# A change to a kernel

A Trainium2 kernel in raw Bass. Each change is traced through the code before it is run; then its result is given, and at the end why.

## The inputs

From the reference program:

~~~python
D_MODEL = 1024
BATCH = 1
SEQ = 2048
DEPTH = 2
DEC_BATCH = 1
DEC_SEQ = 64
PAST_LEN = 1024
CHUNK = 64
N_MIXERS = 2
E_A = D_MODEL
CONV_W = 31
CONV_STATE = CONV_W - 1
E_B = 2 * D_MODEL
H_B = 8
DH_B = E_B // H_B
SGU_CHUNK = 128
EPS = 1e-6
N_A = (DEPTH + 1) // 2
N_B = DEPTH // 2
kernel_name = "chunk_causal_conformer_gmlp_hybrid_step"
_drawn_inputs = setup_inputs
def setup_inputs(seed: int = 0) -> dict:
    key = jax.random.key(seed)
    ks = jax.random.split(key, 20)
    f32 = jnp.float32
    n = jax.random.normal
    return {
        "x_prompt": n(ks[0], (BATCH, SEQ, D_MODEL), f32),
        "x_sample": n(ks[1], (DEC_BATCH, DEC_SEQ, D_MODEL), f32),
        "state_conv": n(ks[2], (N_A, DEC_BATCH, CONV_STATE, E_A), f32) * 0.5,
        "pre_norm_g": 1.0 + 0.02 * n(ks[3], (DEPTH, D_MODEL), f32),
        "post_norm_g": 1.0 + 0.02 * n(ks[4], (DEPTH, D_MODEL), f32),
        "a_w_in": n(ks[5], (N_A, D_MODEL, 3 * E_A), f32) * D_MODEL ** -0.5,
        "a_conv_w": n(ks[6], (N_A, CONV_W, E_A), f32) * CONV_W ** -0.5,
        "a_conv_b": 0.02 * n(ks[7], (N_A, E_A), f32),
        "a_ln_g": 1.0 + 0.02 * n(ks[8], (N_A, E_A), f32),
        "a_ln_b": 0.02 * n(ks[9], (N_A, E_A), f32),
        "a_w_out": n(ks[10], (N_A, E_A, D_MODEL), f32) * E_A ** -0.5,
        "b_w_in": n(ks[11], (N_B, D_MODEL, 3 * E_B), f32) * D_MODEL ** -0.5,
        "b_ln_g": 1.0 + 0.02 * n(ks[12], (N_B, E_B), f32),
        "b_ln_b": 0.02 * n(ks[13], (N_B, E_B), f32),
        "b_w_s": n(ks[14], (N_B, H_B, SGU_CHUNK, SGU_CHUNK), f32) * SGU_CHUNK ** -0.5,
        "b_s_bias": 1.0 + 0.02 * n(ks[15], (N_B, H_B, SGU_CHUNK), f32),
        "b_w_out": n(ks[16], (N_B, E_B, D_MODEL), f32) * E_B ** -0.5,
    }
def setup_inputs(seed=0):
    import zlib
    import numpy as np
    out = dict(_drawn_inputs(seed))
    spreads = {}
    factors = {'post_norm_g': 2.692,
     'a_ln_g': 2.868,
     'a_ln_b': 3.126,
     'b_ln_g': 2.904,
     'b_ln_b': 2.776,
     'b_s_bias': 6.014}
    for name, (base, spread) in spreads.items():
        noise = np.random.default_rng([zlib.crc32(name.encode()), seed]).standard_normal(out[name].shape)
        drawn = base * np.exp(spread * noise) if base else spread * noise
        out[name] = __import__('jax').numpy.asarray(drawn.astype(out[name].dtype))
    for name, factor in factors.items():
        out[name] = (out[name] * factor).astype(out[name].dtype)
    return out
~~~

## The kernel

This version passes the check below. Parts that the changes do not touch are left out, as marked.

~~~python
from contextlib import ExitStack
import concourse.bass as bass
from concourse import mybir
P = 128
D = 1024
EA = 1024
EB = 2048
N_PROMPT, N_SAMPLE = 2048, 64
NT = N_PROMPT + N_SAMPLE
TAPS = 31
EVEN, ODD = 16, 15
HIST = TAPS - 1
GROUPS = 8
KD = D // P
KB = EB // P
JA = EA // P
NTILES = 17
# ... lines 18 to 35 left out
NG = (1, 2)
GW = tuple(t // n for t, n in zip(TH, NG))
# ... lines 38 to 42 left out
SPLITS = (slice(0, 2), slice(2, 5), "B22", "T4")
# ... lines 44 to 51 left out
def rows(t):
    return N_SAMPLE if t == NTILES - 1 else P
# ... lines 54 to 70 left out
def build(nc, x, x_t, wa_in, wa_out, wb_v, wb_uz, wb_out, hist, conv_w, chan_par, pre_g, post_g, b_gb, ws_t, s_bias,
          consts, y_out, conv_out, v_out):
# ... lines 73 to 77 left out
    y_d = nc.dram_tensor("y_scratch", [NTILES, P, KD, P], fp32).ap()
    zs_d = nc.dram_tensor("silu_z_scratch", [NTILES, P, KD, P], fp32).ap()
    x1_d = nc.dram_tensor("x1_scratch", [NT, D], fp32).ap()
    v_d = nc.dram_tensor("v_scratch", [NT, EB], fp32).ap()
    s_d = nc.dram_tensor("s_scratch", [NTILES, P, KB, P], fp32).ap()
    ctx = ExitStack()
    with ctx:
# ... lines 85 to 97 left out
        def sem(name):
            return ctx.enter_context(nc.semaphore(name))
# ... lines 100 to 103 left out
        ss1 = g("ss1", [P, NTILES])
        rn1 = g("rn1", [P, NTILES])
        half_neg = g("half_neg", [P, NTILES])
# ... lines 107 to 116 left out
        r27 = g("r27", [P, 2])
        ss_end = g("ss_end", [P, 1])
        vbs = g("vbs", [P, len(TILES[1]), NQ, 6])
        vmv = g("vmv", [P, NTILES, 2])
        vrs = g("vrs", [P, NTILES])
# ... lines 122 to 133 left out
        Woh = r("Woh", [P, KD, D], f32r)
        wo_at = r.at
        Wol = r("Wol", [P, KD, D], f32r)
        rawo = Region(wo_at, r2_at)("rawo", [P, KD, D])
# ... lines 138 to 152 left out
        for i, (at, end) in enumerate(((r1_at, r2_at), (r2_at, c_at))):
            r = Region(at, end)
            Wbh.append(r(f"Wbh{i}", [P, KD, D], f32r))
            at = r.at
            Wbl.append(r(f"Wbl{i}", [P, KD, D], f32r))
            rawb.append(Region(at, end)(f"rawb{i}", [P, KD, D]))
# ... lines 159 to 168 left out
        xt = [r(f"xt{i}", [P, D]) for i in range(2)] + [rc(f"xt{i}", [P, D]) for i in range(2, 6)]
        xn = [r(f"xn{i}", [P, D]) for i in range(2)]
        xc = [Region(m_at + 8192 + 4096 * i, top)(f"xc{i}", [P, KD, P]) for i in range(2)]
        gpre = r("gpre", [P, D])
# ... lines 173 to 182 left out
        unread = [Region(r2_at + KD * WIDTH[1] * 4 + 4 * D * i, c_at)(f"unread{i}", [P, D]) for i in range(8)]
# ... lines 184 to 186 left out
        for h in range(2):
# ... lines 188 to 197 left out
            o.xn = [r(f"xo{h}{i}", [P, D]) for i in range(2)]
            r = Region(w_at, e_at)
            o.sh.append(r(f"sh{h}1", [P, KD, P], f32r))
            o.x1 = [r(f"x1{h}{i}", [P, D]) for i in range(2)]
            o.t = r(f"to{h}", [P, D])
            if h == 1:
                r = Region(m_at + 3 * KD * P * 4, w_at)
            o.gpost = r(f"gpa{h}", [P, D])
            o.gpre = r(f"gpb{h}", [P, D])
# ... lines 207 to 236 left out
        for h, sums in enumerate(((("S1", r1_at, r1_at + 8192), ("S2", r1_at + 32768, r1_at + 40960),
# ... lines 238 to 241 left out
            for i in range(2):
                for k in range(2):
                    part = (slice(None), slice(k * KH, (k + 1) * KH), slice(i * TH[h], (i + 1) * TH[h]))
# ... lines 245 to 251 left out
        all_k = slice(0, KH)
        SR = [{"S1": [(all_k, at(r1_at + 8192, "S1r0", [P, KH, TH[0]])[:, :, :])],
# ... lines 254 to 256 left out
              {"S1": [(all_k, at(r1_at, "S1r1", [P, KH, TH[1]])[:, :, :])],
               "S2": [(all_k, at(r1_at + 32768, "S2r1", [P, KH, TH[1]])[:, :, :])],
               "S3": [(slice(0, 3), at(r1_at + 41472, "S3ra", [P, 3, TH[1]])[:, :, :]),
                      (slice(3, 4), at(m_at + 10240, "S3rb", [P, 1, TH[1]])[:, :, :])],
# ... lines 261 to 265 left out
        t7b = at(r2_at + 65536, "t7b", [P, D])
# ... lines 267 to 270 left out
        x7 = [at(o, f"x7{i}", [P, D]) for i, o in enumerate((w_at + 16384, w_at + 20480))]
        t7, gpb = at(e_at, "t7", [P, D]), at(e_at + 4096, "gpb", [P, D])
        raw_ahead = [at(e_at + 4096 * i, f"rawa{i}", [P, D]) for i in range(2)]
# ... lines 274 to 276 left out
        PS = ctx.enter_context(nc.psum_tensor("PS", [P, 8, 512], fp32))
        def banks(b, n=2):
            return PS[:, b:b + n, :].rearrange("p b n -> p (b n)")
# ... lines 280 to 300 left out
        o_nr, o_nrm, o_sil, o_sz, o_sh, o_sl, o_main, o_row = (sem(f"o_{n}") for n in
            ("nr", "nrm", "sil", "sz", "sh", "sl", "main", "row"))
        o_sq, o_r2, o_pm, o_post = (sem(f"o_{n}") for n in ("sq", "r2", "pm", "post"))
# ... lines 304 to 314 left out
        u_ldv, u_gb, u_sub, u_vn, u_vom, u_vo, u_add, u_mix, u_mev, u_sst, u_vst = (sem(f"u_{n}") for n in
            ("ldv", "gb", "sub", "vn", "vom", "vo", "add", "mix", "mev", "sst", "vst"))
        q_raw, q_sum, q_copy, q_add, q_s, q_shi, q_slo = (sem(f"q_{n}") for n in
            ("raw", "sum", "copy", "add", "s", "shi", "slo"))
        b_hi, b_lo, b_g = sem("b_hi"), sem("b_lo"), sem("b_g")
        b_lds = [sem(f"b_lds{i}") for i in range(3)]
        b_end = sem("b_end")
# ... lines 322 to 403 left out
        def q_cols(h, part, sub):
            c0 = TH[h] * part + GW[h] * (sub % NG[h])
            return slice(c0, c0 + GW[h])
# ... lines 407 to 437 left out
        def rows_of(dram, t):
            return dram[t * P:t * P + rows(t), :]
        def tiled(dram, h, j):
            full = dram[TILES[h][0]:TILES[h][0] + 8, :, j, :].rearrange("t p n -> p t n")
            return full, dram[NTILES - 1, :, j, 0:N_SAMPLE]
        def oi(t):
            return t if t < 8 else t + 8
        def bi(t):
            return t + 8 if t < 8 else t + NTILES
        def x_loads(slot):
            return sum(1 for t in range(NTILES) if x_slot(t) == slot)
# ... lines 449 to 460 left out
        def s7_before(t):
            return bi(max(u for u in TILES[half_of(t)] if u < t and S7_SLOTS[u] == S7_SLOTS[t])) + 1
# ... lines 463 to 465 left out
        TAIL = NTILES - 1
        def low_half(t):
            return slice(rows(t), 2 * rows(t))
        def b_tile(t):
            return {NTILES - 2: NTILES - 1, NTILES - 1: NTILES - 2}.get(t, t)
        def b_rows(t):
            return rows(b_tile(t))
        def b_pair(t):
            return (0, 4, 2)[(t - TILES[half_of(t)][0]) % 3]
# ... lines 475 to 478 left out
        def _(sp):
            def x_load(t):
# ... lines 481 to 484 left out
                sp.dma_start(xt[x_slot(t)][0:rows(t), :], rows_of(x, t)).then_inc(n1_ld[x_slot(t)], 16)
# ... lines 486 to 515 left out
            def o_load_y(t):
                h = half_of(t)
                if t == TILES[h][0]:
                    sp.wait_ge(a_yst, c_stored(JA * (h + 1) - 1))
                    if h == 0:
                        sp.wait_ge(n1_lo, NTILES)
# ... lines 522 to 525 left out
            def o_load_z(t):
# ... lines 527 to 533 left out
                if t >= TILES[h][0] + 2:
                    sp.wait_ge(o_main, oi(t) - 1)
                sp.dma_start(ob[h].zb[t % 2][:, :, 0:rows(t)], zs_d[t, :, :, 0:rows(t)]).then_inc(o_ldz[t % 2], 16)
            def o_load_x(t):
# ... lines 538 to 541 left out
                sp.dma_start(ob[h].x1[t % 2][0:rows(t), :], rows_of(x, t)).then_inc(o_ldx[t % 2], 16)
            def o_loads(h):
# ... lines 544 to 548 left out
                else:
                    sp.wait_ge(o_main, bi(7) + 1)
                sp.dma_start(ob[h].gpost[:, :], post_g[0:1, :].to_broadcast([P, D])).then_inc(o_g, 16)
                o_load_x(first)
                sp.dma_start(ob[h].gpre[:, :], pre_g[1:2, :].to_broadcast([P, D])).then_inc(o_g2, 16)
# ... lines 554 to 563 left out
            def v_load(h, q):
                s = NQ * h + q
                for k in range(KD):
                    if q == 0 and k % 2 == 0:
                        sp.wait_ge(o_row, 4 * h + k // 2 + 1)
                    if k == 0 and q == 1:
                        sp.wait_ge(o_main, oi(TILES[h][-1]) + 1)
# ... lines 571 to 608 left out
            def vt_load(h, j):
                c0, first = slice(j * P, (j + 1) * P), TILES[h][0]
# ... lines 611 to 635 left out
                if h == 1 and k == 0:
                    sp.wait_ge(u_mm, q_mm(h, "M5", last))
                if h == 1 and k == 6:
                    sp.wait_ge(u_mm, q_mm(h, "M4", last))
                    sp.wait_ge(u_mu, q_gated(h, 1, KB - 1))
                sp.dma_start(b_raw(h, i), wb_out[k * P:(k + 1) * P, :]).then_inc(w_raw[k], 16)
            def s_load(t, part=1):
                h, i = half_of(t), t - TILES[half_of(t)][0]
                ks, done = slice(0, KB), s7_landed(t)[0]
                if in_parts(t) and part == 0:
                    ks = slice(0, EARLY)
                    sp.wait_ge(u_sst, 16 * KB * h + 16 * (h + 1) * EARLY)
                    if t == 1:
                        sp.wait_ge(a_yst, c_stored(NBLK - 1))
                    else:
                        sp.wait_ge(u_mm, q_mm(h, "M6" if i else "M7", SUBS[h] - 1))
                if in_parts(t) and part == 1:
                    ks, done = slice(EARLY, KB), b_ldp
                    sp.wait_ge(u_sst, u_stored(h))
                if i == 2:
                    sp.wait_ge(u_mev, KB * (h + 1))
                    if h == 1:
                        sp.wait_ge(u_vst, 16 * KB)
                if i >= 3:
                    sp.wait_ge(o_main, s7_before(t))
                sp.dma_start(st7[s7_slot(t)][:, ks, 0:b_rows(t)], s_d[b_tile(t), :, ks, 0:b_rows(t)]).then_inc(done, 16)
            def b_load_x(t):
                if t >= 2:
                    sp.wait_ge(b_st[t % 2], 16 * (t // 2))
                sp.dma_start(x7[t % 2][0:b_rows(t), :], rows_of(x1_d, b_tile(t))).then_inc(n1_ld[t % 2], 16)
            def q_stage(h):
                vt_load(h, 0)
                if h == 0:
                    sp.wait_ge(q_slo, s_split(h, "S3"))
                    sbb_load(h)
                for j in range(KB):
                    if j + 1 < KB:
                        for b in ("B12", "B22", "B11", "B21"):
                            q_load(h, b, j + 1)
                        vt_load(h, j + 1)
                    if h == 0:
                        for part in range(3):
                            c_loads(("U", j, part))
            def b_stage(h):
                first, n = TILES[h][0], len(TILES[h])
                if h == 1:
                    wb_load(h, 0)
                s_load(first, 0)
                s_load(first + 1, 0)
                if h == 0:
                    for i in AHEAD:
                        wb_load(h, i)
                for i in range(h, AHEAD[0]):
                    wb_load(h, i)
                if h == 1:
                    for i in AHEAD:
                        wb_load(h, i)
                for i in range(AHEAD[-1] + 1, KB):
                    wb_load(h, i)
                s_load(first, 1)
                s_load(first + 1, 1)
                s_load(first + 2)
                sp.wait_ge(b_lo, KB * h + AHEAD[-1] + 1)
                sp.dma_start(gpb[:, :], post_g[1:2, :].to_broadcast([P, D])).then_inc(b_g, 16)
                b_load_x(first)
                b_load_x(first + 1)
                for i in range(n):
                    for t in s7_next(h, i):
                        s_load(t)
                    if i + 2 < n:
                        b_load_x(first + i + 2)
                    if h == 0 and i == 3:
                        sp.wait_ge(o_main, bi(3) + 1)
                        o_load_y(8)
                        o_load_z(8)
                        o_load_y(9)
                        o_load_y(10)
                if h == 0:
                    for k in range(KD):
# ... lines 715 to 723 stand in the diff
            for t in range(1, 3):
                x_load(t)
            a_load(0)
            for t in range(3, 5):
                x_load(t)
            a_load(1)
            x_load(5)
            a_load(2)
            for t in range(6, 8):
                x_load(t)
            sp.dma_start(par[:, :], chan_par).then_inc(ld_filters, 16)
            sp.dma_start(c_d[:, :, HIST + N_PROMPT:2 * HIST + N_PROMPT], hist).then_inc(ld_hist, 16)
            for t in range(8, 10):
                x_load(t)
                x_turned(t)
            sp.wait_ge(n1_sc, 6)
            sp.dma_start(cw[:, :, :], conv_w).then_inc(ld_filters, 16)
            x_load(10)
            x_load(11)
            x_turned(10)
            for n in range(2 * UNITS_A):
                if n >= 3 and 12 + n < NTILES:
                    x_load(12 + n)
                if n + 3 < 2 * UNITS_A:
                    a_load(n + 3)
                if n < 3:
                    x_load(12 + n)
                if n == 2:
                    c_load(0)
                for t in X_TURNED.get(n, ()):
                    x_turned(t)
                c_loads(("A", n))
                if 25 <= n < 25 + KD:
                    wo_load(0, n - 25)
                if n == 41:
                    o_load_y(0)
                    o_load_z(0)
                    o_load_y(1)
                    o_load_y(2)
            o_loads(0)
            v_stage(0)
            q_stage(0)
            b_stage(0)
            o_loads(1)
            v_stage(1)
            q_stage(1)
            b_stage(1)
        @block.gpsimd
        def _(pool):
            eps_sums = [0]
            def add_eps(src):
                nc.gpsimd.tensor_scalar(src, src, EPS, None, ALU.add).then_inc(p_eps, 1)
                eps_sums[0] += 1
                pool.wait_ge(p_eps, eps_sums[0])
            def rsqrt(src, dst, n, done):
                add_eps(src[0:n])
                nc.gpsimd.tensor_tensor(dst[0:n], src[0:n], half_neg[0:n, 0:1], ALU.pow).then_inc(done, 1)
            def a_low(n):
                pool.wait_ge(a_hi, n + 1)
                pool.wait_ge(a_lo, n)
                nc.gpsimd.tensor_tensor(kp(Wl[n % 3]), kp(raw[n % 3]), kp(Wh[n % 3]).bitcast(fp32), ALU.subtract)\
                    .then_inc(a_lo, 1)
            def a_low_added(n):
                pool.wait_ge(a_hi, a_turned(n))
                nc.gpsimd.dma_start(kp(Wl[n % 3]), wa_in[n % UNITS_A, :, :], accum_op=ALU.add).then_inc(a_lot[n % 3], 16)
            def n1_rsqrt(t):
                pool.wait_ge(n1_sq, t + 1)
                s = slice(t, t + 1)
                rsqrt(ss1[:, s], rn1[:, s], rows(t), n1_r)
            def c_store(b):
                h, j = b // JA, b % JA
                pool.wait_ge(a_prod, a_count(UNITS_A * h + 3 * j + 1, NCH[h] - 1))
                c0 = HIST + ORG[h]
                nc.gpsimd.dma_start(c_d[j, :, c0:c0 + 1024], cs[:, 0:1024]).then_inc(a_cst, 16)
                if h == 1:
                    nc.gpsimd.dma_start(c_d[j, :, PADDED - N_SAMPLE:PADDED], cs[:, 1024:1088]).then_inc(a_cst, 16)
            def z_store(b):
                h, j = b // JA, b % JA
# ... lines 802 to 817 left out
            def o_step(h, i):
                first, n = TILES[h][0], len(TILES[h])
                if 0 <= i - 1 < n:
                    t = first + i - 1
                    pool.wait_ge(o_sq, oi(t) + 1)
# ... lines 823 to 825 left out
                if 0 <= i - 1 < n:
# ... lines 827 to 829 left out
                    nc.gpsimd.dma_start(rows_of(x1_d, t), ob[h].x1[t % 2][0:rows(t), :]).then_inc(o_st[t % 2], 16)
                if h == 0 and 0 <= i < n:
                    y_stores(("O", i))
            def v_stage(h):
# ... lines 834 to 843 left out
                s = slice(first, first + n)
# ... lines 845 to 852 left out
            def q_add_ahead(h, b, j):
# ... lines 854 to 859 left out
                else:
# ... lines 861 to 863 left out
                    one_in, two_in, op = "T3", "B11", ALU.add
# ... lines 865 to 883 left out
            def b_end_rsqrt(t):
                n, s = b_rows(t), slice(t % 2, t % 2 + 1)
                add_eps(ss7[0:n, s])
                pool.wait_ge(o_sq, bi(t) + 2)
                nc.gpsimd.tensor_tensor(ss7[0:n, s], ss7[0:n, s], ss_end[0:n, :], ALU.add).then_inc(p_sum, 1)
                pool.wait_ge(p_sum, 1)
                nc.gpsimd.tensor_tensor(r27[0:n, s], ss7[0:n, s], half_neg[0:n, 0:1], ALU.pow).then_inc(o_r2, 1)
# ... lines 891 to 896 left out
            def b_stage(h):
                for i, t in enumerate(TILES[h]):
                    pool.wait_ge(o_sq, bi(t) + 1)
                    if t == NTILES - 1:
                        b_end_rsqrt(t)
                        continue
                    rsqrt(ss7[:, t % 2:t % 2 + 1], r27[:, t % 2:t % 2 + 1], b_rows(t), o_r2)
                    pool.wait_ge(o_post, bi(t) + 1)
                    nc.gpsimd.dma_start(rows_of(y_out, b_tile(t)), x7[t % 2][0:b_rows(t), :]).then_inc(b_st[t % 2], 16)
# ... lines 906 to 917 left out
            for n in range(2 * UNITS_A):
                h, j, m = unit_a(n)
                for i in (2 * n, 2 * n + 1):
                    if 9 + i < NTILES:
# ... lines 922 to 943 left out
            for s in range(2):
                pool.wait_ge(b_st[s], 16 * len(range(s, NTILES - 1, 2)))
        @block.scalar
        def _(act):
            def square_mean(out, src, acc_out, done):
                nc.scalar.activation(out, src, ACT.Square, scale=D ** -0.5, accum_out=acc_out).then_inc(done, 1)
# ... lines 950 to 968 left out
            def a_chunk(n, c):
# ... lines 970 to 974 left out
                if m == 0:
# ... lines 976 to 978 left out
                    nc.scalar.activation(cs[:, c0:c0 + w], PS[:, p % A_BANKS, 0:w], ACT.Sigmoid).then_inc(a_sig, 1)
                if m == 2:
# ... lines 981 to 983 left out
                    nc.scalar.activation(zc[:, c0:c0 + w], PS[:, p % A_BANKS, 0:w], ACT.Silu).then_inc(a_zs, 1)
# ... lines 985 to 1002 left out
            def o_square(t):
                h, n, s = half_of(t), rows(t), t % 2
                act.wait_ge(o_main, oi(t) + 1)
# ... lines 1006 to 1013 left out
                square_mean(ob[h].xn[s][0:n, :], banks(2 * s)[0:n, :], ss3[0:n, s:s + 1], o_sq)
            def n2_square(t):
                h, n, s = half_of(t), rows(t), t % 2
                act.wait_ge(o_post, oi(t) + 1)
                square_mean(ob[h].xn[s][0:n, :], ob[h].x1[s][0:n, :], ss2[0:n, s:s + 1], n2_sq)
            def o_high(t):
                o, n, s = ob[half_of(t)], rows(t), t % 2
                act.wait_ge(o_sz, t + 1)
                if t >= TILES[half_of(t)][0] + 2:
                    act.wait_ge(o_main, oi(t) - 1)
# ... lines 1024 to 1050 left out
            def v_stage(h):
# ... lines 1052 to 1062 left out
                for q in range(NQ):
                    for i in range(n):
# ... lines 1065 to 1080 left out
                        if first + i == TAIL:
                            nc.scalar.activation(vb[u % 5][0:m, :], PS[low_half(TAIL), v_bank(h, q, i), :], ACT.Copy)\
                                .then_inc(t_copy, 1)
                            act.wait_ge(t_sum, q + 2)
                        nc.scalar.activation(vb[u % 5][0:m, :], PS[0:m, v_bank(h, q, i), :], ACT.Gelu).then_inc(v_gel, 1)
# ... lines 1086 to 1114 left out
            def s_high(h, n, parts=None):
# ... lines 1116 to 1119 left out
                for ks, raw in SR[h][n][parts or slice(None)]:
                    nc.scalar.activation(QAh[h][n][:, ks, :], raw, ACT.Copy).then_inc(q_shi, 1)
            def copy_ab(h, sub):
# ... lines 1123 to 1127 left out
                nc.scalar.activation(PS[:, 1 + sub % 2, 0:GW[h]], PS[:, 0, 0:GW[h]], ACT.Copy).then_inc(q_copy, 1)
            def copy_bc(h, sub):
# ... lines 1130 to 1134 left out
                nc.scalar.activation(PS[:, 3, 0:GW[h]], PS[:, 1 + sub % 2, 0:GW[h]], ACT.Copy).then_inc(q_copy, 1)
            def copy_m7(h, sub):
# ... lines 1137 to 1139 left out
                nc.scalar.activation(m7[h][sub % 2][:, :], PS[:, 4, 0:GW[h]], ACT.Copy).then_inc(q_copy, 1)
            def gelu_11(h, sub):
# ... lines 1142 to 1147 left out
                nc.scalar.activation(gu[h][:, q_cols(h, 0, sub)], PS[:, 0, 0:GW[h]], ACT.Gelu).then_inc(u_gel, 1)
# ... lines 1149 to 1156 left out
            def silu_12(h, sub):
# ... lines 1158 to 1165 left out
                nc.scalar.activation(sz[:, q_cols(h, 0, sub)], PS[:, 3, 0:GW[h]], ACT.Silu).then_inc(u_silu, 1)
            def q_stage(h):
# ... lines 1168 to 1170 left out
                s_high(h, "S3", slice(0, 1))
                if h == 0:
                    copy_ab(h, 0)
                if h == 1:
                    s_high(h, "S3", slice(1, 2))
# ... lines 1176 to 1231 left out
            def t_high(t, part=1):
                h, i = half_of(t), t - TILES[half_of(t)][0]
                ks = slice(0, KB)
                if in_parts(t) and part == 0:
                    ks = slice(0, EARLY)
                    if i == 0:
                        act.wait_ge(u_mm, q_mm(h, ("M5", "M2")[h], SUBS[h] - 1))
                if in_parts(t) and part == 1:
                    ks = slice(EARLY, KB)
# ... lines 1241 to 1243 left out
                if i >= 3:
                    act.wait_ge(o_main, s7_before(t))
                n, s = b_rows(t), s7_slot(t)
                nc.scalar.activation(s7h[s][:, ks, 0:n], st7[s][:, ks, 0:n], ACT.Copy).then_inc(b_sh, 1)
            def b_square(t):
                act.wait_ge(o_main, bi(t) + 1)
                if t > TILES[half_of(t)][0]:
                    act.wait_ge(o_sq, bi(t))
                if t > TILES[half_of(t)][0] + 1:
                    act.wait_ge(o_r2, bi(t) - 1)
                n, s, b = b_rows(t), t % 2, b_pair(t)
                if b_tile(t) == TAIL:
                    nc.scalar.activation(t7b[0:n, :], banks(b)[low_half(TAIL), :], ACT.Copy).then_inc(t_copy, 1)
                    act.wait_ge(t_sum, NQ + 2)
                square_mean(t7b[0:n, :], banks(b)[0:n, :], ss7[0:n, s:s + 1], o_sq)
            def b_end_squares(t):
                n, s, b = b_rows(t), t % 2, b_pair(t)
                act.wait_ge(o_main, bi(t) + 1)
                act.wait_ge(o_sq, bi(t))
                act.wait_ge(o_r2, bi(t) - 1)
                square_mean(t7b[0:n, 0:512], PS[0:n, b, :], ss7[0:n, s:s + 1], o_sq)
                act.wait_ge(o_main, bi(t) + 2)
                square_mean(t7b[0:n, 512:D], PS[0:n, b + 1, :], ss_end[0:n, :], o_sq)
            def b_stage(h):
# ... lines 1268 to 1273 left out
                for i in range(n):
                    t = first + i
                    if t == NTILES - 1:
# ... lines 1277 to 1323 left out
        def _(dve):
            def split_low(out, full, hi, done):
                nc.vector.tensor_tensor(out, full, hi.bitcast(fp32), ALU.subtract).then_inc(done, 1)
            def n1_scale(t):
# ... lines 1328 to 1333 left out
                nc.vector.scalar_tensor_tensor(out=xn[s][0:n, :], in0=xt[x_slot(t)][0:n, :], scalar=rn1[0:n, t:t + 1],
                                               in1=factors[0:n, :], op0=ALU.mult, op1=ALU.mult).then_inc(n1_sc, 1)
            def n1_scale_turned(t):
# ... lines 1337 to 1339 left out
                for k in range(KD):
                    last = nc.vector.scalar_tensor_tensor(out=xc[s][:, k, 0:n], in0=xc[s][:, k, 0:n],
                                                          scalar=par[:, P_PRE + k:P_PRE + k + 1],
                                                          in1=PS[:, 6 + s, 0:n], op0=ALU.mult, op1=ALU.mult)
# ... lines 1344 to 1357 left out
            def conv_step(b, k):
# ... lines 1359 to 1363 left out
                def filtered(out, first, src, w, start):
                    if start:
                        return nc.vector.tensor_scalar(out, src, w, None, ALU.mult)
                    return nc.vector.scalar_tensor_tensor(out=out, in0=src, scalar=w, in1=first, op0=ALU.mult, op1=ALU.add)
                if k == 0:
# ... lines 1369 to 1371 left out
                    ins = nc.vector.tensor_tensor(pair[:, 0:m + ODD], taken(1, m + ODD), taken(2, m + ODD), ALU.add)
# ... lines 1373 to 1380 left out
                if k == AT_Y0:
                    if b >= 1:
                        dve.wait_ge(a_yst, c_stored(b - 1))
                    ins = nc.vector.scalar_tensor_tensor(out=yc[:, 0:2 * m:2], in0=acc[:, 0:m], scalar=bias, in1=q1,
                                                         op0=ALU.add, op1=ALU.add)
                if k == AT_OVER:
                    ins = nc.vector.scalar_tensor_tensor(out=over[:, 0:m], in0=acc[:, 1:m + 1], scalar=bias, in1=q1,
                                                         op0=ALU.subtract, op1=ALU.add)
                if k >= AT_BOTH:
# ... lines 1390 to 1392 left out
                    ins = nc.vector.scalar_tensor_tensor(out=out, in0=pair[:, i:i + m], scalar=w, in1=over[:, 0:m],
                                                         op0=ALU.mult, op1=ALU.subtract if i == 0 else ALU.add)
# ... lines 1395 to 1400 left out
            def a_chunk(n, c):
# ... lines 1402 to 1413 left out
                if m == 1:
                    dve.wait_ge(a_sig, a_count(n - 1, c))
                    dve.wait_ge(a_mm, p + 1)
                    nc.vector.tensor_tensor(cs[:, c0:c0 + w], PS[:, p % A_BANKS, 0:w], cs[:, c0:c0 + w], ALU.mult)\
# ... lines 1418 to 1422 left out
            def o_normal(t):
# ... lines 1424 to 1426 left out
                nc.vector.tensor_tensor(b, b, bc(PS[:, 7, 0:n], n), ALU.mult).then_inc(o_nr, 1)
                dve.wait_ge(o_nr, t + 1)
                nc.vector.tensor_tensor(b, b, bc(PS[:, 7, n:2 * n], n), ALU.subtract).then_inc(o_nrm, 1)
            def o_stats(t, half):
                n = rows(t)
                dve.wait_ge(o_ytr, 2 * t + half + 1)
                nc.vector.bn_stats(bst[0:n, half, :], PS[0:n, 6, :]).then_inc(o_bn, 1)
# ... lines 1434 to 1436 left out
            def o_mean(t):
                n, s = rows(t), slice(t % 2, t % 2 + 1)
                dve.wait_ge(o_rs, t + 1)
                nc.vector.tensor_tensor(rm3[0:n, s], mv[0:n, t % 2, 0:1], rs3[0:n, s], ALU.mult).then_inc(o_rm, 1)
            def tail_sum(out, low, count):
                dve.wait_ge(t_copy, count)
                nc.vector.tensor_tensor(out, out, low, ALU.add).then_inc(t_sum, 1)
            def o_gain(t):
# ... lines 1445 to 1447 left out
                dve.wait_ge(o_sq, oi(t) + 1)
                nc.vector.tensor_tensor(ob[h].t[0:n, :], banks(2 * s)[0:n, :], ob[h].gpost[0:n, :], ALU.mult)\
                    .then_inc(o_pm, 1)
            def o_post_norm(t):
                o, n, s = ob[half_of(t)], rows(t), t % 2
                dve.wait_ge(o_r2, oi(t) + 1)
                dve.wait_ge(o_pm, oi(t) + 1)
                dve.wait_ge(o_ldx[s], 16 * (t // 2 + 1))
                nc.vector.scalar_tensor_tensor(out=o.x1[s][0:n, :], in0=o.t[0:n, :], scalar=r23[0:n, s:s + 1],
                                               in1=o.x1[s][0:n, :], op0=ALU.mult, op1=ALU.add).then_inc(o_post, 1)
            def o_gate(t):
# ... lines 1459 to 1462 left out
                nc.vector.tensor_tensor(b, o.yb[y_slot(t)][:, :, 0:n], b, ALU.mult).then_inc(o_sz, 1)
            def n2_scale(t):
# ... lines 1465 to 1469 left out
                nc.vector.scalar_tensor_tensor(out=o.xn[s][0:n, :], in0=o.x1[s][0:n, :], scalar=rn2[0:n, s:s + 1],
                                               in1=o.gpre[0:n, :], op0=ALU.mult, op1=ALU.mult).then_inc(n2_sc, 1)
# ... lines 1472 to 1515 left out
            def v_stage(h):
# ... lines 1517 to 1533 left out
                for q in range(NQ):
                    for i in range(n):
# ... lines 1536 to 1546 left out
                        if t == TAIL:
                            tail_sum(PS[0:m, v_bank(h, q, i), :], vb[u % 5][0:m, :], q + 2)
# ... lines 1549 to 1555 left out
            def v_norm(j):
                parts = ((P, slice(0, 8), slice(8, 16), 8), (N_SAMPLE, slice(8, 9), slice(16, 17), 1))
# ... lines 1558 to 1565 left out
                for n, ts, of, k in parts:
                    b = vt[0:n, ts, :]
                    nc.vector.tensor_tensor(b, b, vrs[0:n, of].unsqueeze(2).to_broadcast([n, k, P]), ALU.mult)\
# ... lines 1569 to 1573 left out
                nc.vector.tensor_tensor(vo[:, :], vt[0:N_SAMPLE, 8, :], gb[:, 0, :], ALU.mult).then_inc(u_vom, 1)
                dve.wait_ge(u_vom, j + 1)
                nc.vector.tensor_tensor(vo[:, :], vo[:, :], gb[:, 1, :], ALU.add).then_inc(u_vo, 1)
# ... lines 1577 to 1581 left out
            def u_add_bias(h, j):
# ... lines 1583 to 1587 left out
                nc.vector.scalar_tensor_tensor(out=addj[:, :], in0=rsb[:, j // 2, :],
                                               scalar=par[:, P_BB + j:P_BB + j + 1], in1=sbb[:, j // 2, :],
                                               op0=ALU.mult, op1=ALU.add).then_inc(u_add, 1)
            def u_mixed(h, j):
# ... lines 1592 to 1596 left out
                if h == 1:
                    nc.vector.scalar_tensor_tensor(out=m6[:, 1024:1088], in0=PS[:, 5, 0:N_SAMPLE], scalar=g1,
                                                   in1=addj[:, 0:N_SAMPLE], op0=ALU.mult, op1=ALU.add)
                nc.vector.scalar_tensor_tensor(
                    out=m6[:, 0:1024].rearrange("p (a n) -> p a n", n=P),
                    in0=banks(b).rearrange("p (a n) -> p a n", n=P), scalar=g1,
                    in1=addj[:, :].unsqueeze(1).to_broadcast([P, 8, P]), op0=ALU.mult, op1=ALU.add).then_inc(u_mev, 1)
            def q_add_up(h, b, j):
# ... lines 1605 to 1610 left out
                if b == "T2":
# ... lines 1612 to 1615 left out
                    one_in, two_in, op = "T3", "B11", ALU.add
# ... lines 1617 to 1636 left out
            def s_add(h, step):
                n = step[0:2]
                first = {"S1a": ("A21h", "A22h", ALU.add), "S2a": ("S1", "A11h", ALU.subtract),
                         "S3a": ("A11h", "A21h", ALU.subtract), "S4a": ("A12h", "S2h", ALU.subtract)}
                more = {"S1b": ("A21l", ALU.add), "S1c": ("A22l", ALU.add), "S2b": ("A11l", ALU.subtract),
                        "S3b": ("A11l", ALU.add), "S3c": ("A21l", ALU.subtract), "S4b": ("A12l", ALU.add),
# ... lines 1643 to 1714 left out
            def add_22(h, sub):
# ... lines 1716 to 1722 left out
                nc.vector.tensor_tensor(sz[:, q_cols(h, 1, sub)], PS[:, 3, 0:GW[h]], m7[h][sub % 2][:, :], ALU.add)\
                    .then_inc(q_add, 1)
            def add_21(h, sub):
# ... lines 1726 to 1729 left out
                nc.vector.tensor_tensor(gu[h][:, q_cols(h, 1, sub)], PS[:, 1 + sub % 2, 0:GW[h]], m7[h][sub % 2][:, :],
                                        ALU.add).then_inc(q_add, 1)
            def q_gate_u(h, part, j):
                c = slice(part * TH[h], (part + 1) * TH[h])
                dve.wait_ge(u_gel, q_gel(h, ("C11", "C21")[part], q_last(h, j)))
                dve.wait_ge(u_mev, KB * h + j + 1)
                nc.vector.tensor_tensor(m6[:, c], m6[:, c], gu[h][:, c], ALU.mult).then_inc(u_mu, 1)
            def q_gate_z(h, j):
                dve.wait_ge(u_silu, q_silu(h, "C12", q_last(h, j)))
                dve.wait_ge(u_mu, q_gated(h, 1, j))
                c = slice(0, WIDTH[h])
                nc.vector.tensor_tensor(m6[:, c], m6[:, c], sz[:, c], ALU.mult).then_inc(u_mz, 1)
            def q_stage(h):
                first, last = TILES[h][0], SUBS[h] - 1
                s_low(h, "S3")
                if h == 0:
                    s_add(h, "S4a")
                    dve.wait_ge(v_rs, 1)
                    nc.vector.scalar_tensor_tensor(out=vneg[:, :], in0=vmv[:, 0:8, 0], scalar=-1.0, in1=vrs[:, 0:8],
                                                   op0=ALU.mult, op1=ALU.mult).then_inc(v_neg, 1)
# ... lines 1750 to 1752 left out
                    s_add(h, "S4b")
                u_sums(h)
                if h == 0:
                    q_low(h, "B22", 0)
                    q_low(h, "T4", 0)
                    q_add_up(h, "T3", 1)
                    q_add_up(h, "T2", 1)
                    q_low(h, SPLITS[0], 1)
                    s_add(h, "S4c")
                s_low(h, "S4")
                if h == 1:
                    q_low(h, "B22", 0)
                    q_low(h, "T4", 0)
                for j in range(KB):
                    if j > 0:
                        p = q_last(h, j - 1)
                        if h == 1:
                            u_mixed(h, j - 1)
                        add_22(h, p)
                        q_add_up(h, "T1", j)
                        q_add_up(h, "T4", j)
                        if h == 0:
                            u_mixed(h, j - 1)
                        q_low(h, SPLITS[1], j)
                        q_gate_u(h, 0, j - 1)
                    fill(("U", j, 0) if h == 0 else None)
                    fill(("U", j, 1) if h == 0 else None)
                    if j > 0:
                        add_21(h, p)
                        q_low(h, "B22", j)
                        q_low(h, "T4", j)
                    if h == 0:
                        u_add_bias(h, j)
                        if 0 < j < KB - 1:
                            q_low(h, SPLITS[0], j + 1)
                    if j > 0:
                        q_gate_u(h, 1, j - 1)
                        q_gate_z(h, j - 1)
                    fill(("U", j, 2) if h == 0 else None)
                    if h == 1:
                        add_22(h, 2 * j)
                        v_norm(j)
                        u_add_bias(h, j)
                        add_21(h, 2 * j)
                        if j + 1 < KB:
                            q_low(h, SPLITS[0], j + 1)
                if h == 1:
                    b_low(h, 0)
                add_22(h, last)
                if h == 0:
                    t_low(first + 1, 0)
                t_low(first, 0)
                if h == 0:
                    b_low(h, 0)
                    b_low(h, 1)
                u_mixed(h, KB - 1)
                for i in range(1 if h == 1 else 2, 4):
                    b_low(h, i)
                if h == 1:
                    t_low(first + 1, 0)
                q_gate_u(h, 0, KB - 1)
                add_21(h, last)
                q_gate_u(h, 1, KB - 1)
                q_gate_z(h, KB - 1)
            def b_low(h, i):
                k = K_ORDER[h][i]
                dve.wait_ge(b_hi, KB * h + i + 1)
                split_low(Wbl[k // 8][:, k % 8, :], b_raw(h, i), Wbh[k // 8][:, k % 8, :], b_lo)
            def t_low(t, part=1):
                dve.wait_ge(b_sh, b_split(t, part))
                i, n = s7_slot(t), b_rows(t)
                ks = slice(0, KB)
                if in_parts(t):
                    ks = (slice(0, EARLY), slice(EARLY, KB))[part]
                low = s7h[i][:, ks, low_half(TAIL)] if b_tile(t) == TAIL else s7l[i][:, ks, 0:n]
                split_low(low, st7[i][:, ks, 0:n], s7h[i][:, ks, 0:n], b_sl)
            def b_gain(t):
                n = b_rows(t)
                if b_tile(t) == TAIL:
# ... lines 1832 to 1846 stand in the diff
                    b_low(h, i)
                t_low(first, 1)
                t_low(first + 1, 1)
                t_low(first + 2)
                dve.wait_ge(b_g, 16 * (h + 1))
                dve.wait_ge(b_lo, KB * (h + 1))
                for i in range(n):
                    t = first + i
                    if h == 0 and i == n - 1:
                        for k in range(KD):
                            wo_low(1, k)
                    b_gain(t)
                    b_post_norm(t)
                    for u in s7_next(h, i):
                        t_low(u)
                    if h == 0 and 4 <= i < 7:
                        o_step(1, i - 7)
            nc.vector.memset(vmv[:, :, :], 0.0).then_inc(c_pad, 1)
            n1_scale(0)
            n1_scale(1)
            a_low(0)
            for t in range(8):
                n1_low(t)
                if t + 2 < TURNED:
                    n1_scale(t + 2)
            for i, n in ((0, HIST), (CONV_W[0] + HIST, 2), (CONV_W[1] + HIST, 2)):
                nc.vector.memset(cp[:, i:i + n], 0.0).then_inc(c_pad, 1)
            dve.wait_ge(ld_filters, 32)
            nc.vector.tensor_tensor(cg[:, :, :], cw[:, :, 0:2 * ODD:2], cw[:, :, 1:2 * ODD:2], ALU.add).then_inc(c_pad, 1)
            dve.wait_ge(c_pad, 5)
            for n, c in a_order:
                a_chunk(n, c)
                if c == NCH[1] - 1 and 43 <= n < 46:
                    o_step(0, n - 46)
            for i in range(len(TILES[0])):
                o_step(0, i)
            v_stage(0)
            q_stage(0)
            b_stage(0)
            for i in range(len(TILES[1])):
                o_step(1, i)
            v_stage(1)
            q_stage(1)
            b_stage(1)
        @block.tensor
        def _(pe):
            def three(out, wh, wl, xh, xl, start, stop, seeded=False):
                nc.tensor.matmul(out, wh, xh, start=start, stop=False, skip_group_check=seeded)
                nc.tensor.matmul(out, wh, xl, start=False, stop=False, skip_group_check=seeded)
                return nc.tensor.matmul(out, wl, xh, start=False, stop=stop, skip_group_check=seeded)
            def pair(out, x, wh, wl, start, stop):
                nc.tensor.matmul(out, x, wh, start=start, stop=False)
                return nc.tensor.matmul(out, x, wl, start=False, stop=stop)
            def n1_transpose(t):
                n = rows(t)
                pe.wait_ge(n1_sc, t + 1)
                if t >= 2:
                    pe.wait_ge(n1_lo, t - 1)
                b = 4 if t % 2 else 6
                for k in range(KD):
                    last = nc.tensor.transpose(banks(b)[:, k * P:k * P + n], xn[t % 2][0:n, k * P:(k + 1) * P],
                                               ident[0:n, 0:n])
                last.then_inc(n1_tr, 1)
            def n1_spread(t):
                n = rows(t)
                pe.wait_ge(n1_r, t + 1)
                if t < TURNED + 2:
                    pe.wait_ge(n1_lo, TURNED - 1)
                else:
                    pe.wait_ge(n1_sc, t - 1)
                nc.tensor.transpose(PS[:, 6 + t % 2, 0:n], rn1[0:n, t:t + 1].to_broadcast([n, P]), ident[0:n, 0:n])\
                    .then_inc(n1_tr, 1)
            def a_first_chunk():
                for half in range(2):
                    pe.wait_ge(n1_lo, 2 * (half + 1))
                    cols = slice(256 * half, 256 * (half + 1))
                    for k in range(KD):
                        last = three(PS[:, 0, cols], Wh[0][:, k, :], Wl[0][:, k, :], HAh[0][:, k, cols],
                                     HAl[0][:, k, cols], k == 0, k == KD - 1, seeded=True)
# ... lines 1926 to 1930 left out
            def a_chunk(n, c):
# ... lines 1932 to 1946 left out
                if n == UNITS_A and c == 0:
                    pe.wait_ge(n1_lo, NTILES)
                if (n, c) == (0, 0):
                    last = a_first_chunk()
                else:
                    for k in range(KD):
                        last = three(PS[:, p % A_BANKS, 0:w], Wh[s][:, k, :], Wl[s][:, k, :], HAh[h][:, k, c0:c0 + w],
# ... lines 1954 to 1957 left out
            def o_transpose(t, half):
# ... lines 1959 to 1961 left out
                if t == 0 and half == 0:
                    pe.wait_ge(n1_lo, NTILES)
# ... lines 1964 to 1967 left out
                for k in range(4):
                    last = nc.tensor.transpose(PS[0:n, 6, k * P:(k + 1) * P], y[:, 4 * half + k, 0:n], ident)
                last.then_inc(o_ytr, 1)
            def o_spread(t):
# ... lines 1972 to 1975 left out
                for i, column in enumerate((rs3, rm3)):
                    last = nc.tensor.transpose(PS[:, 7, i * n:(i + 1) * n], column[0:n, s:s + 1].to_broadcast([n, P]),
                                               ident[0:n, 0:n])
                last.then_inc(o_bc, 1)
            def n2_transpose(t):
# ... lines 1981 to 1985 left out
                if t == 8:
                    pe.wait_ge(o_pm, bi(7) + 1)
# ... lines 1988 to 1991 left out
            def o_ready(t):
# ... lines 1993 to 1997 left out
                if i >= 2:
                    pe.wait_ge(o_pm, oi(t) - 1)
                elif h == 1:
                    pe.wait_ge(o_pm, bi(6 - i) + 1)
# ... lines 2002 to 2005 left out
            def o_product(t, c, k):
                o, n, s = ob[half_of(t)], rows(t), t % 2
                if t == TAIL:
                    return pair(PS[:, 2 * s + c, :], o.sh[s][:, k, :], Woh[:, k, 512 * c:512 * (c + 1)],
                                Wol[:, k, 512 * c:512 * (c + 1)], k == 0, k == KD - 1)
                return three(PS[0:n, 2 * s + c, :], o.sh[s][:, k, 0:n], o.sl[s][:, k, 0:n],
                             Woh[:, k, 512 * c:512 * (c + 1)], Wol[:, k, 512 * c:512 * (c + 1)], k == 0, k == KD - 1)
            def o_stage(h):
                first, n = TILES[h][0], len(TILES[h])
                for i in range(n - 1):
# ... lines 2016 to 2036 left out
                    last.then_inc(o_main, 1)
# ... lines 2038 to 2048 left out
                last.then_inc(o_main, 1)
            def v_free(h, q, i):
# ... lines 2051 to 2061 left out
                else:
                    t = last if last % 2 == b // 2 else last - 1
                    pe.wait_ge(o_pm, oi(t) + 1)
            def v_product(h, q, i, k):
                t = TILES[h][i]
                s, n = (NQ * h + q) % 2, rows(t)
                if t == TAIL:
                    return pair(PS[:, v_bank(h, q, i), :], HBpair[:, k, :], Vh[s][:, k, :],
                                Vl[s][:, k, :], k == 0, k == KD - 1)
                return three(PS[0:n, v_bank(h, q, i), :], in_half(HBh[h], t)[:, k, :], in_half(HBl[h], t)[:, k, :],
# ... lines 2072 to 2097 left out
            def u_row_sums(h):
                pe.wait_ge(u_mask, h + 1)
                for i in range(2):
                    pe.wait_ge(v_gel, v_last(h, MIX + i))
                    last = nc.tensor.matmul(PS[:, MIX + i, :], one.to_broadcast([P, P]), kp(wst[:, 4 * i:4 * (i + 1), :]),
                                            start=True, stop=True)
                last.then_inc(u_rsmm, 1)
            def u_mixing(h, j):
# ... lines 2106 to 2111 left out
                for i in range(8):
                    last = nc.tensor.matmul(PS[:, MIX + i // 4, i % 4 * P:(i % 4 + 1) * P], vt[:, i, :],
                                            wst[:, j // 2, :], start=True, stop=True)
                if h == 1:
                    if j == 0:
                        pe.wait_ge(u_rest, 1)
                    last = nc.tensor.matmul(PS[:, 5, 0:N_SAMPLE], vt[:, 8, :], wst[:, j // 2, 0:N_SAMPLE],
                                            start=True, stop=True)
                last.then_inc(u_mix, 1)
            def q_product(h, m, sub):
# ... lines 2122 to 2144 left out
                cols = slice(GW[h] * (sub % NG[h]), GW[h] * (sub % NG[h] + 1))
                for k in range(KH):
                    w = slice(k * P, (k + 1) * P)
# ... lines 2148 to 2151 left out
                    last = three(PS[:, bank, 0:GW[h]], wh, wl, QAh[h][a][:, k, cols], QAl[h][a][:, k, cols],
# ... lines 2153 to 2162 left out
            def b_row(t, i, c):
                h, s, n = half_of(t), s7_slot(t), b_rows(t)
                k = K_ORDER[h][i]
                if b_tile(t) == TAIL:
                    return pair(PS[:, b_pair(t) + c, :], s7h[s][:, k, :], Wbh[k // 8][:, k % 8, 512 * c:512 * (c + 1)],
                                Wbl[k // 8][:, k % 8, 512 * c:512 * (c + 1)], i == 0, i == KB - 1)
                return three(PS[0:n, b_pair(t) + c, :], s7h[s][:, k, 0:n], s7l[s][:, k, 0:n],
                             Wbh[k // 8][:, k % 8, 512 * c:512 * (c + 1)],
                             Wbl[k // 8][:, k % 8, 512 * c:512 * (c + 1)], i == 0, i == KB - 1)
            def b_first_tiles(h):
# ... lines 2173 to 2175 left out
                for t, i in order:
# ... lines 2177 to 2191 left out
                    if i == KB - 1:
                        last.then_inc(o_main, 1)
            def b_stage(h):
                first, n = TILES[h][0], len(TILES[h])
                b_first_tiles(h)
                for i in range(2, n):
# ... lines 2198 to 2202 left out
                    else:
                        pe.wait_ge(o_pm, bi(t) - 2)
# ... lines 2205 to 2207 left out
                    for c in range(2):
# ... lines 2209 to 2217 left out
                        if t == NTILES - 1 and c == 0:
                            last.then_inc(o_main, 1)
                    last.then_inc(o_main, 1)
            def b_last_tile(t):
# ... lines 2222 to 2233 left out
                last.then_inc(o_main, 1)
            pe.wait_ge(c_neg, 2)
            pe.wait_ge(n1_g, 16)
            for c in range(2):
                last = nc.tensor.matmul(PS[:, 2 + c, :], ones_row[:, :], gpre[0:1, 512 * c:512 * (c + 1)],
                                        start=True, stop=True)
            last.then_inc(n1_g, 1)
            def warm(count):
                for i in range(count):
                    nc.tensor.matmul(PS[:, 1, 0:P], ident, ident, start=True, stop=True)
# ... lines 2244 to 2269 left out
def kernel(x_prompt, x_sample, state_conv, pre_norm_g, post_norm_g, a_w_in, a_conv_w, a_conv_b, a_ln_g, a_ln_b,
# ... lines 2271 to 2284 left out
    turned = np.zeros((NTILES * P, D), np.float32)
    turned[0:NT] = tokens
    turned = turned.reshape(NTILES, P, KD, P).transpose(0, 3, 2, 1)[TURNED:]
# ... lines 2288 to 2307 left out
    outs = {"y_out": (NT, D), "conv_out": (P, JA, 2, HIST), "v_out": (N_SAMPLE, EB)}
# ... lines 2309 to 2322 left out
~~~

## The check

Each version is built for the chip and then run in the instruction-level simulator with its race detector on. The run must end, and the outputs must be finite and agree with the reference within bounds. A version can fail by a data race, a semaphore race, a deadlock, NaN or inf, wrong values, a read of memory that it has not written, or a refusal by the build. The simulator fills memory that was never written with NaN and refuses most reads of bytes that still belong to an earlier tile.

## Change 1, to the kernel above

~~~diff
--- before.py
+++ after.py
@@ -715,9 +715,11 @@
                         wo_load(1, k)
                 else:
                     t = NTILES - 1
-                    sp.wait_ge(o_post, bi(t) + 1)
-                    sp.dma_start(rows_of(y_out, b_tile(t)), x7[t % 2][0:b_rows(t), :]).then_inc(b_end, 16)
-                    sp.wait_ge(b_end, 16)
+                    for c in range(2):
+                        cols = slice(512 * c, 512 * (c + 1))
+                        sp.wait_ge(o_post, bi(t) + 1 + c)
+                        sp.dma_start(rows_of(y_out, b_tile(t))[:, cols], x7[t % 2][0:b_rows(t), cols]).then_inc(b_end, 16)
+                    sp.wait_ge(b_end, 32)
             x_load(0)
             sp.dma_start(con[:, :], consts).then_inc(ld_con, 16)
             sp.dma_start(gpre[0:1, :], pre_g[0:1, :]).then_inc(n1_g, 16)
@@ -1832,15 +1834,23 @@
                     tail_sum(banks(b_pair(t))[0:n, :], t7b[0:n, :], NQ + 2)
                 if t > 0:
                     dve.wait_ge(o_post, bi(t))
-                dve.wait_ge(o_sq, bi(t) + (2 if t == NTILES - 1 else 1))
+                if t == NTILES - 1:
+                    for c in range(2):
+                        cols = slice(512 * c, 512 * (c + 1))
+                        dve.wait_ge(o_main, bi(t) + 1 + c)
+                        nc.vector.tensor_tensor(t7[0:n, cols], PS[0:n, b_pair(t) + c, :], gpb[0:n, cols], ALU.mult)\
+                            .then_inc(o_pm, 1)
+                    return
+                dve.wait_ge(o_sq, bi(t) + 1)
                 nc.vector.tensor_tensor(t7[0:n, :], banks(b_pair(t))[0:n, :], gpb[0:n, :], ALU.mult).then_inc(o_pm, 1)
             def b_post_norm(t):
                 n, s = b_rows(t), t % 2
                 dve.wait_ge(o_r2, bi(t) + 1)
-                dve.wait_ge(o_pm, bi(t) + 1)
+                dve.wait_ge(o_pm, bi(t) + (2 if t == NTILES - 1 else 1))
                 dve.wait_ge(n1_ld[s], 16 * (x_loads(s) + t // 2 + 1))
-                nc.vector.scalar_tensor_tensor(out=x7[s][0:n, :], in0=t7[0:n, :], scalar=r27[0:n, s:s + 1],
-                                               in1=x7[s][0:n, :], op0=ALU.mult, op1=ALU.add).then_inc(o_post, 1)
+                for cols in (slice(0, 512), slice(512, D)) if t == NTILES - 1 else (slice(0, D),):
+                    nc.vector.scalar_tensor_tensor(out=x7[s][0:n, cols], in0=t7[0:n, cols], scalar=r27[0:n, s:s + 1],
+                                                   in1=x7[s][0:n, cols], op0=ALU.mult, op1=ALU.add).then_inc(o_post, 1)
             def b_stage(h):
                 first, n = TILES[h][0], len(TILES[h])
                 for i in range(4, KB):
~~~

### Trace

1. The diff, hunk by hunk.
 - SP, end of `b_stage(1)`: the single store of `x7[t % 2]` to `y_out` becomes two 512-column stores. They wait on `o_post` at `bi(t) + 1 + c`, and the closing wait on `b_end` goes from 16 to 32.
 - DVE `b_gain`, last tile only: the wait on `o_sq` is removed. Two multiplies read `PS[0:n, b_pair(t) + c, :]` and `gpb`, write halves of `t7`, wait on `o_main` at `bi(t) + 1 + c`, and add two to `o_pm`.
 - DVE `b_post_norm`: the `o_pm` wait becomes `bi(t) + 2` for the last tile, and the operation splits into two column halves with two increments of `o_post`.

2. Numbers for the last tile. `t = NTILES - 1 = 16`. `bi(16) = 16 + 17 = 33`. `b_tile(16) = 15`, so `b_rows(16) = 128` and `n = 128`, which is all four quadrants. `TILES[1]` starts at 8, so `b_pair(16) = (0, 4, 2)[8 % 3] = 2`, giving banks 2 and 3. The slot `s = 16 % 2 = 0`. The swapped tile `t = 15` is the TAIL, so the `t7b`/`tail_sum` branch of `b_gain` does not run at `t = 16`.

3. Do the `o_post` counts agree? Before `t = 16`, `o_post_norm` has added one for each of the 17 tiles and `b_post_norm` one for each of the 16 earlier tiles, 33 in all, and `dve.wait_ge(o_post, bi(t))` waits for 33. The two new halves raise it to 34 and 35. SP waits for 34 with `c = 0` and 35 with `c = 1`. The increments come from one strict FIFO engine and are attached to the writing instructions, so 34 means columns 0:512 are written and 35 means 512:1024 are. While SP reads the first half, DVE writes only the second half of `x7[0]`. The ranges are disjoint, and so are the `y_out` columns.

4. Does `b_end` become ambiguous? Two DMAs share it, and the Trainium skill's DMA page warns that intermediate values say nothing about which DMA has landed. The only printed wait is for 32, the sum of both full increments, so every one of them must have arrived. That count holds.

5. `o_pm` counts. The multiply for `c = 0` takes it from 33 to 34 and that for `c = 1` to 35. `b_post_norm` waits for `bi(t) + 2 = 35`, so both halves of `t7` are complete before either is read. Does a printed later wait on `o_pm` depend on the old total? No printed work follows tile 16 of half 1, so the extra increment does not shift any other wait. For `t < 16` the expression stays at `bi(t) + 1`.

6. Overwriting `t7`: tile 15's post norm reads all of it, and `o_post >= 33` is waited on before the new multiplies. Overwriting `x7[0]`: its load is covered by the unchanged `n1_ld` wait. `gpb` is landed by `b_g`, waited on at `16 * (h + 1)` before the loop. Widths match: 512 PSUM fp32 columns, 512 of `gpb`, 512 of `t7`. Each multiply has one PSUM input, so the limit of one for VectorE is kept.

7. Is the PE data ready? PE adds one to `o_main` after the `c = 0` product of the last tile (`if t == NTILES - 1 and c == 0`) and another after `c = 1`; the variant `b_last_tile` is mostly left out, ending in one printed increment. ACT uses the same thresholds: `act.wait_ge(o_main, bi(t) + 1)` before bank `b`, and `bi(t) + 2` before bank `b + 1`. So 34 opens bank 2 and 35 opens bank 3. The DVE reads follow the matmul writes, and while DVE reads bank 2, PE writes bank 3, a separate bank.

8. What did the removed wait do? The old line was `dve.wait_ge(o_sq, bi(t) + 2)` for this tile. ACT's `b_end_squares(16)` issues `square_mean(t7b[0:n, 0:512], PS[0:n, b, :], ...)` after `o_main >= 34`, incrementing `o_sq` to 34, then the same on `PS[0:n, b + 1, :]` after `o_main >= 35`, taking it to 35. Formerly DVE touched banks 2 and 3 only after both squares had completed.

9. Can ACT and DVE now be in bank 2 at once? ACT's waits before the first square are `o_main >= 34`, `o_sq >= 33` and `o_r2 >= 32`. DVE's waits before the first multiply are `o_post >= 33` and `o_main >= 34`. The earlier conditions concern tiles 14 and 15, which normally finish while PE is running tile 16. Both engines are then released by the very same increment, and both stream 512 columns of bank 2 over partitions 0:128. Is there an indirect edge? `o_post >= 33` comes from DVE's own tile-15 work, which follows `o_r2` and `o_sq` of tile 15 only. ACT never waits on `o_pm` here. Nothing orders the pair.

10. Bank 3 has the same pattern. ACT waits for `o_main >= 35` and then reads it; DVE's second multiply waits for `o_main >= 35` and reads it. The `o_r2` wait in `b_post_norm`, which does imply both squares, comes after both multiplies, too late to separate them.

11. Both accesses are reads, so does that close the suspicion? The Trainium skill's PSUM page says it does not: any two different engines on one bank × quadrant at the same time raise `PSUM_COLLISION`, ScalarE read with VectorE read included, and the readers mostly get wrong data. For every other tile `b_gain` keeps `dve.wait_ge(o_sq, bi(t) + 1)`, and `o_gain` waits on `o_sq` likewise, so square and gain are serialized elsewhere. Whether the detector reports a pair of reads is not shown by the code; the check does count a PSUM bank conflict as a race.

12. Remaining places: Pool's `b_end_rsqrt` still waits for both squares before `r27`, and `r27` is read only after `o_r2 >= 34`. `t7b`, which ACT writes, is not touched by the new DVE lines. No wait lacks its increment, so no hang appears.

13. Weighing: the store split, the semaphore totals and the operand shapes hold. The one fault is the unordered ACT and DVE access to banks 2 and 3 across all quadrants, released by one common increment. The values themselves would be right if reads never disturbed each other, so the doubt is only whether two reads are flagged. The expected failure is a PSUM bank conflict between `b_end_squares` and the new multiplies in `b_gain`.

Verdict before the run: it fails with a data race (chance of passing: 27 in 100).

### Result

The version failed with a data race.

~~~text
PsumBankConflict: PSUM bank conflict (core 0): Activation READ(PS) and the earlier DVE READ(PS) both use PSUM bank 2, partitions 0-31, and nothing orders them: the earlier instruction is DVE instruction #2017 and engine Activation is only synchronized with DVE instructions through #2014.
Prior Instruction I-9806 : DVE TensorTensor wait:S[o_main]>=34 out=[dt.float32@t7_233_set:[[1024, 128], [1, 512]]] in=[dt.float32@PS_set+1024:[[4096, 128], [1, 512]], dt.float32@gpb_234_set:[[1024, 128], [1, 512]]] op=AluOpType.mult  update:S[o_pm]++1
Current Instruction I-5166 : ACT Activation wait:S[o_r2]>=32 out=[dt.float32@t7b_221_set:[[1024, 128], [1, 512]], dt.float32@ss7_63_set:[[2, 128], [1, 1]]] in=[dt.float32@PS_set+1024:[[4096, 128], [1, 512]], 0, 0.03125, 0] func=ActivationFunctionType.Square  update:S[o_sq]++1
~~~

## Trying a fix

Step 9 found this fault, and step 10 its twin in bank 3. I-9806 is the first new multiply (`o_main` >= 34), I-5166 the first square of `b_end_squares` (`o_r2` >= 32). Each multiply must follow its own bank's square: `o_sq` >= 34, then 35.

~~~diff
--- before.py
+++ after.py
@@ -1838,5 +1838,5 @@
                     for c in range(2):
                         cols = slice(512 * c, 512 * (c + 1))
-                        dve.wait_ge(o_main, bi(t) + 1 + c)
+                        dve.wait_ge(o_sq, bi(t) + 1 + c)
                         nc.vector.tensor_tensor(t7[0:n, cols], PS[0:n, b_pair(t) + c, :], gpb[0:n, cols], ALU.mult)\
                             .then_inc(o_pm, 1)
~~~

The square of bank 2 brings `o_sq` to 34 and that of bank 3 to 35, each after its `o_main` wait, so the new waits order the multiplies behind PE and ACT alike. Bank 2 may be multiplied while ACT squares bank 3. No count changes and ACT never waits for these multiplies, so no cycle arises. The remaining risk is a fault in the split `o_post` handoff or the two stores that the first message hid. Chance of passing: 91 in 100.

The patched version passed the check.

The pass confirms that waiting for `o_sq` at 34 and then 35 orders both multiplies behind their squares, and the check found no second fault in the split `o_post` handoff or the two stores; the patched version was not run on a chip. It cures the fault and adds no order beyond one square before its own multiply. Given up is the overlap of the two reads of one bank; bank 2's multiply need not wait for bank 3's square.

## Why change 1 failed

The deciding rule is on the Trainium skill's PSUM page: two engines may not use one bank and quadrant at the same time, reads against reads included. By that page a chip would be harmed as well: `PSUM_COLLISION` and mostly wrong data when the reads overlap. The chip was not run. Before the change, DVE's wait for `o_sq` at `bi(t) + 2` held both banks' reads back until both squares had completed.

The trace in hindsight. The forecast was right, and by the reported cause. Steps 8 and 9 decided it. The trace's counts for the last tile hold: `bi(16)` = 33, banks 2 and 3, thresholds 34 and 35. Step 6 is false in a detail that changes nothing: it says that tile 15's post norm reads all of `t7`, but `b_rows(15)` = 64, so it reads only rows 0 to 63. Rows 64 to 127 were last read for tile 14, which `o_post >= 33` covers too. The doubt in step 11, whether a pair of reads is flagged, is settled by READ against READ in the message. The message names only bank 2; step 10's bank 3 pair follows from the same lines, and the patched version orders it too. Step 7 rested partly on the left-out body of `b_last_tile`; the passing run agrees with the counts there.

To carry over. When a wait on another engine's completion is replaced by a wait on the producer both engines share, check whether the two consumers now read the same PSUM bank and quadrant unordered; two reads conflict as well.
